# A change to a kernel

A Trainium2 kernel in raw Bass. Each change is traced through the code before it is run; then its result is given, and at the end why.

## The inputs

From the reference program:

~~~python
D_MODEL = 1024
BATCH = 1
SEQ = 512
DEPTH = 1
CHUNK = 64
A_HEADS = D_MODEL // 128
A_HEAD_DIM = 64
A_LEFT_CHUNKS = 8
A_BAND = A_LEFT_CHUNKS + 1
A_MAX_REL = 128
B_HEADS = D_MODEL // 128
B_Q_LORA = D_MODEL // 4
B_KV_LORA = D_MODEL // 8
B_NOPE = 64
B_ROPE = 32
B_V_DIM = 64
B_QK_DIM = B_NOPE + B_ROPE
ROPE_THETA = 10000.0
Q_BLOCK = 128
A_WIDTH = A_HEADS * A_HEAD_DIM
B_WIDTH = B_HEADS * B_V_DIM
D_MIX = A_WIDTH + B_WIDTH
IN_COLS = 3 * A_WIDTH + B_Q_LORA + B_KV_LORA + B_ROPE
D_FF = ((8 * D_MODEL // 3 + 127) // 128) * 128
EPS = 1e-6
NEG_INF = -1e30
CONV_WIDTH = D_MODEL // 2
RWKV_WIDTH = D_MODEL - CONV_WIDTH
RWKV_HEAD = 64
RWKV_HEADS = RWKV_WIDTH // RWKV_HEAD
CONV_K = 31
DECAY_LORA = 64
A_LORA = 64
GATE_LORA = 160
D_FF_2 = 2816
FFN_CONV_K = 3
N_RWKV_IN = 3 * RWKV_WIDTH + DECAY_LORA + A_LORA + GATE_LORA
N_IN = 2 * CONV_WIDTH + N_RWKV_IN
RMS_EPS = 1e-6
LN_EPS = 1e-5
LNX_EPS = 64e-5
_drawn_inputs = setup_inputs
def setup_inputs(seed=0):
    out = dict(first_inputs(seed))
    for name, value in second_inputs(seed + 1).items():
        if name != "x":
            out[name + "_2"] = value
    return out
def setup_inputs(seed=0):
    import zlib
    import numpy as np
    out = dict(_drawn_inputs(seed))
    spreads = {}
    factors = {'mix_norm': 4.59,
     'a_q_norm': 8.0,
     'a_k_norm': 8.0,
     'b_q_lat_norm': 8.0,
     'b_kv_lat_norm': 7.97,
     'b_q_nope_norm': 8.0,
     'b_q_rope_norm': 8.0,
     'b_k_nope_norm': 8.0,
     'b_k_rope_norm': 8.0,
     'ffn2_norm': 2.696,
     'mix_pre_g_2': 2.737,
     'mix_post_g_2': 3.769,
     'conv_dw_b_2': 7.093,
     'conv_ln_g_2': 15.96,
     'conv_ln_b_2': 37.096,
     'w2_2': 5.873,
     'k_k_2': 39.82,
     'k_a_2': 3.992,
     'lnx_g_2': 18.68,
     'lnx_b_2': 50.85,
     'ffn_pre_g_2': 2.869,
     'ffn_post_g_2': 4.144,
     'ffn_dw_b_2': 7.506}
    for name, (base, spread) in spreads.items():
        noise = np.random.default_rng([zlib.crc32(name.encode()), seed]).standard_normal(out[name].shape)
        drawn = base * np.exp(spread * noise) if base else spread * noise
        out[name] = __import__('jax').numpy.asarray(drawn.astype(out[name].dtype))
    for name, factor in factors.items():
        out[name] = (out[name] * factor).astype(out[name].dtype)
    return out
~~~

## The kernel

This version passes the check below. Parts that the changes do not touch are left out, as marked.

~~~python
from contextlib import ExitStack
import numpy as np
import concourse.bass as bass
from concourse import mybir
P = 128
T = 512
NT = T // P
D = 1024
KD = D // P
DFF = 2816
KF = DFF // P
CH = 64
NC = T // CH
RING = 4
# ... lines 15 to 20 left out
F32 = mybir.dt.float32
F32R = mybir.dt.float32r
ALU = mybir.AluOpType
ACT = mybir.ActivationFunctionType
AXX = mybir.AxisListType.X
SLABS = [("gu1", 2 * KF), ("down1", 24), ("in1", 16), ("uq", 2), ("ukv", 1), ("out1", 8),
         ("gu2", 2 * KF), ("down2", 24), ("in2", 23), ("out2", 8), ("up", 2 * KF), ("down3", 24)]
def starts(items):
    at, n = {}, 0
    for name, count in items:
        at[name] = n
        n += count
    return at, n
SLAB_AT, N_SLABS = starts(SLABS)
N_LOADS = -(-N_SLABS // RING) * RING
VEC_COLS = [("ffn1_norm", 8), ("mix_norm", 8), ("a_q_norm", 1), ("a_k_norm", 1), ("b_q_lat_norm", 2),
            ("b_kv_lat_norm", 1), ("b_q_nope_norm", 1), ("b_q_rope_norm", 1), ("b_k_nope_norm", 1),
            ("b_k_rope_norm", 1), ("ffn2_norm", 8), ("final_norm", 8), ("ada_b", 48),
            ("mix_pre_g", 8), ("mix_post_g", 8), ("conv_w", 4 * CONV_K), ("conv_b", 4),
            ("conv_ln_g", 4), ("conv_ln_b", 4), ("mu", 15), ("w0", 4), ("a0", 4), ("k_k", 4),
            ("k_a", 4), ("r_k", 4), ("lnx_g", 4), ("lnx_b", 4), ("ffn_pre_g", 8), ("ffn_post_g", 8),
            ("ffn_dw_w", 3 * 2 * KF), ("ffn_dw_b", 2 * KF)]
VEC_AT, N_VEC = starts(VEC_COLS)
BOTH_COLS = [("ident", 128), ("head2", 2), ("ones", 1)]
BLOCK1_COLS = [("head4", 4), ("quarter", 1), ("swap", 128)]
BLOCK2_COLS = [("eye64", 64), ("su", 64), ("iu", 64), ("niu", 64), ("np0", 64), ("nq0", 64),
               ("off32", 64), ("off64", 64), ("center", 128), ("block", 128), ("mean512", 128), ("keep", 512)]
BOTH_AT, N_BOTH = starts(BOTH_COLS)
BLOCK1_AT, N_BLOCK1 = starts(BLOCK1_COLS)
BLOCK2_AT, N_BLOCK2 = starts(BLOCK2_COLS)
HI_AT = {"ffn1": 0, "mix": 1, "ffn2": 2, "mixpre": 3, "ffnpre": 4}
SCALED_AT = {"mixpre": 0, "mixpost": 1, "ffnpre": 2, "ffnpost": 3}
NORMS = ["ffn1", "mix", "ffn2", "mixpre", "mixpost", "ffnpre", "ffnpost"]
LATE = ["ffn1", "mix", "ffn2"]
SUMMED = [n for n in NORMS if n != "ffnpre"]
RK_STEPS = ["tv", "tk tb tq", "ar+p0", "mr+mt", "q0", "q1 p1", "x", "p2+r1", "q2", "r2 q3", "r3", "rt1", "y1", "r4",
            "rt2", "y2", "r5", "w+z", "g+rho", "hd", "y", "d"]
def recurrence_plan():
    plan, made, unit = {}, 0, 0
    first = RK_STEPS.index("q0") + 1
    order = [(0, step) for step in RK_STEPS[:-1]] + [(1, step) for step in RK_STEPS[:first]] + [(0, RK_STEPS[-1])] + \
        [(1, step) for step in RK_STEPS[first:]]
    for half, step in order:
        for g in range(2):
            for item in step.split():
                parts = item.split("+")
                unit += unit % 2 if len(parts) == 2 else 0
                made += 1
                for i, name in enumerate(parts):
                    plan[half, name, g] = (made, unit % 6, i, len(parts))
                unit += len(parts)
    return plan
RK_PLAN = recurrence_plan()
LORA = [(G, i, 4 + i) for G in range(4) for i in range(2)] + [(G, 2, 4 + n % 2) for n, G in enumerate((0, 1, 3, 2))]
LORA_AT = {(G, i): n + 1 for n, (G, i, _) in enumerate(LORA)}
IN1_ORDER = [0, 1, 2, 3, 4, 5, "uq0", 6, 7, "uq1", 8, 9, "ukv", 10, 11, 12, 13, 14, 15]
IN1_POS = {unit: SLAB_AT["in1"] + i for i, unit in enumerate(IN1_ORDER)}
IN1_FROM = [SLAB_AT["in1"] + u if isinstance(u, int) else SLAB_AT["uq"] + ("uq0", "uq1", "ukv").index(u) for u in IN1_ORDER]
IN1_NAMES = ["cq0", "cq1", "ckv0", "kr0"] + [f"qa{j}" for j in range(4)] + [f"ka{j}" for j in range(4)]
LATENTS = {"uq0": ["qn0", "qn1", "qn2"], "uq1": ["qn3", "qr0", "qr1"],
           "ukv": ["kn0", "kn1", "kn2", "kn3", "vb0", "vb1", "vb2", "vb3"]}
MADE, NORMED = {}, {}
for _unit in IN1_ORDER[:15]:
    for _name in LATENTS.get(_unit, [IN1_NAMES[_unit]] if isinstance(_unit, int) else []):
        MADE[_name] = len(MADE)
        if _name[:2] != "vb":
            NORMED[_name] = len(NORMED)
NORM_GROUP = {name: max(i - 1, 0) for name, i in NORMED.items()}
N_HEAD_NORMS = len(NORMED) - 1
def names_of(unit):
    return LATENTS.get(unit, [IN1_NAMES[unit]] if unit in range(12) else [])
SUMS_AFTER = {"kr0": ["cq0", "cq1"], "qa0": ["ckv0", "kr0"], "qn0": ["qa0"], "qa2": ["qa1", "qn0"], "qa3": ["qn1", "qn2"],
              "qn3": ["qa2"], "ka0": ["qa3", "qn3"], "ka1": ["qr0", "qr1"], "kn1": ["ka0"], "ka2": ["ka1"],
              "ka3": ["kn0", "kn1", "kn2"], "va0": ["kn3"], "va1": ["ka2", "ka3"]}
LOGS_AFTER = {"ckv0": ["cq1"], "qa0": ["ckv0", "kr0"], "qa1": ["qa0"], "qa2": ["qa1", "qn0"], "qa3": ["qn1"],
              "qn3": ["qn2", "qa2"], "ka0": ["qa3", "qn3"], "ka1": ["qr0"], "kn2": ["qr1", "ka0"], "kn3": ["ka1"],
              "ka3": ["kn0", "kn1", "kn2"], "va": ["kn3", "ka2", "ka3"]}
ROOTS_AFTER = {"kr0": ["cq1"], "qa0": ["ckv0", "kr0"], "qn2": ["qa0"], "qa2": ["qa1", "qn0"], "qn3": ["qn1"],
               "qr1": ["qn2", "qa2"], "ka0": ["qa3", "qn3"], "kn2": ["qr0", "qr1", "ka0"], "kn3": ["ka1"],
               "ka3": ["kn0", "kn1", "kn2"], "va": ["kn3", "ka2", "ka3"]}
LOWS_AFTER = {"cq1": ["cq0", "cq1"], "ckv0": ["ckv0"], "kr0": ["kr0"], "qa0": ["qa0"], "qn0": ["qa1"], "qn2": ["qn0", "qn1", "qn2"],
              "qa2": ["qa2"], "qa3": ["qa3"], "qr0": ["qn3"], "qr1": ["qr0", "qr1"], "ka0": ["ka0"], "ka1": ["ka1"],
              "vb3": ["kn0", "kn1", "kn2"], "ka2": ["kn3"], "ka3": ["ka2", "ka3"]}
APPLIED_AFTER = {"kr0": ["cq0", "cq1"], "qn1": ["ckv0"], "qa2": ["kr0", "qa0"], "qa3": ["qa1", "qn0"], "qr1": ["qn1"],
                 "ka0": ["qn2", "qa2"], "ka1": ["qa3", "qn3"], "vb3": ["qr0", "qr1", "ka0"], "ka3": ["ka1"],
                 "va": ["kn0", "kn1", "kn2", "kn3", "ka2", "ka3"]}
def constants():
    p = np.arange(P)
    t = np.arange(CH)
    s = p[:, None] % CH
    c = {
        "ident": np.eye(P), "swap": np.eye(P)[:, (p // 32) * 32 + (p + 16) % 32],
        "head2": p[:, None] // 64 == np.arange(2), "head4": p[:, None] // 32 == np.arange(4),
        "ones": np.ones((P, 1)), "quarter": p[:, None] < 32,
        "eye64": s == t, "su": s < t, "iu": s <= t, "niu": -1.0 * (s <= t),
        "np0": -1.0 * ((s < t) & (s // 16 == t // 16)), "nq0": -1.0 * ((s > t) & (s // 16 == t // 16)),
        "off32": (s // 32 == t // 32) & (s // 16 > t // 16),
        "off64": s // 32 > t // 32,
        "keep": np.broadcast_to(np.arange(T) % CH != 0, (P, T)),
        "block": p[:, None] // 64 == p[None, :] // 64,
        "center": np.eye(P) - (p[:, None] // 64 == p[None, :] // 64) / 64.0,
        "mean512": np.full((P, P), 1.0 / 512),
    }
    tables = [np.ascontiguousarray(np.concatenate([np.asarray(c[k]).astype(np.float32) for k, _ in cols], 1))
              for cols in (BOTH_COLS, BLOCK1_COLS, BLOCK2_COLS)]
    inv = (1.0 / (np.float32(10000.0) ** (np.arange(0, 32, 2, dtype=np.float32) / np.float32(32)))).astype(np.float32)
    ang = (np.arange(T, dtype=np.float32)[:, None] * inv[None, :]).astype(np.float32)
    j = p % 16
    sign = np.where(p % 32 < 16, -1.0, 1.0)[:, None]
    rope = np.stack([np.cos(ang).T[j], np.sin(ang).T[j] * sign], 1).astype(np.float32)
    return (*tables, np.ascontiguousarray(rope))
def build(nc, x_in, slabs, ada_in, vec_in, both_in, block1_in, block2_in, rope_in, relb_in, lora_in, g2b_in,
          y_out):
    ctx = ExitStack()
    with ctx:
        base = -(-nc.sbuf_base // 64) * 64
        cursor = [base]
        def place(name, cols, dt=F32, offset=None):
            if offset is None:
                offset = cursor[0]
                cursor[0] += -(-4 * cols // 64) * 64
            return nc.alloc_sbuf_tensor_at(name, [P, cols], dt, offset=offset)
        def tiles(t, n, w=T):
            return t[:, 0:n * w].rearrange("p (n w) -> p n w", n=n)
        xT_t = place("xT", KD * T)
        h_at = cursor[0]
        hi_t, lo_t = place("h_hi", KD * T, F32R), place("h_lo", KD * T, F32R)
        w_at = cursor[0]
        wraw_t, whi_t = place("w_raw", RING * SLAB), place("w_hi", RING * SLAB, F32R)
        wlo_t = place("w_lo", RING * SLAB, F32R, offset=w_at)
        adaw_t, silc_t = place("adaw", 2 * SLAB), place("silc", SLAB)
        tmp_at = cursor[0]
        tmp_t = place("tmp", 6 * T)
        tmp_r = place("tmp_r", 6 * T, F32R, offset=tmp_at)
        vec_t, both_t = place("vec", N_VEC), place("both", N_BOTH)
        block_at = cursor[0]
        block2_t = place("block2", N_BLOCK2)
        block1_t = place("block1", N_BLOCK1, offset=block_at)
        mod_t, small_t = place("mod", 48 + 32), place("small", 256)
        g2b_at = cursor[0]
        g2b_t = place("g2b", T)
        masks_t = place("masks", 3 * P, F32R, offset=g2b_at)
        ones_t = masks_t[:, :].bitcast(F32)
        arena = cursor[0]
        acth_t, actl_t = place("act_hi", KF * T, F32R), place("act_lo", KF * T, F32R)
        assert cursor[0] <= nc.sbuf_usable_end, (cursor[0], nc.sbuf_usable_end)
        xT, h_hi, h_lo = tiles(xT_t, KD), tiles(hi_t, KD), tiles(lo_t, KD)
        w_raw, w_hi, w_lo = (tiles(t, RING, SLAB) for t in (wraw_t, whi_t, wlo_t))
        tmp, tmp_r = tiles(tmp_t, 6), tiles(tmp_r, 6)
        masks = {n: masks_t[:, P * i:P * i + P] for i, n in enumerate((64, 32, 128))}
        act_hi, act_lo = tiles(acth_t, KF), tiles(actl_t, KF)
        def slot(name, at, n, dt=F32, w=T):
            assert at * T + n * w <= 2 * KF * T, name
            return tiles(place(name, n * w, dt, offset=arena + 4 * T * at), n, w)
        qa, ka, qn, kn = slot("qa", 0, 4), slot("ka", 4, 4), slot("qn", 8, 4), slot("kn", 12, 4)
        qr, kr, va = slot("qr", 16, 2), slot("kr", 18, 1), slot("va", 19, 4)
        cq, ckv = slot("cq", 23, 2), slot("ckv", 25, 1)
        cq_hi, cq_lo = slot("cq_hi", 26, 2, F32R), slot("cq_lo", 28, 2, F32R)
        ckv_hi, ckv_lo = slot("ckv_hi", 30, 1, F32R), slot("ckv_lo", 31, 1, F32R)
        rope, vb, relb = tmp[:, 0:2, :], slot("vb", 34, 4), slot("relb", 40, 4)
        adaw, silc = tiles(adaw_t, 2, SLAB), silc_t[:, :]
        probT = slot("probT_even", 23, 2), slot("probT_odd", 38, 2)
        hi_spare, rs_spare = slot("hi_spare", 38, 2, F32R), slot("rs_spare", 32, 1)
        square_hi = [tmp_r[:, 4, :], tmp_r[:, 5, :], hi_spare[:, 0, :], hi_spare[:, 1, :]]
        square_of = [(tmp[:, b, :], square_hi[b], tmp_r[:, b, :]) for b in range(4)]
        prob, maskb = slot("prob", 25, 8), slot("maskb", 33, 1)
        arena_t = place("in_arena", 2 * KF * T, offset=arena)
        in_arena = tiles(arena_t, 2 * KF)
# ... lines 189 to 235 left out
        def S(name):
            if name not in sems:
                sems[name] = ctx.enter_context(nc.semaphore(name))
            return sems[name]
        def by_feature(e, c):
            return e, c
        def by_token(e, c):
            return c % 2, 2 * (c // 2) + e
        def block_of(m, lies, e, g, c):
            p, n = lies(e, c)
            return m[CH * p:CH * p + CH, g, CH * n:CH * n + CH]
        def two_blocks(m, first, apart, lies, e, g, c):
            p, n = lies(e, c)
            both = m[CH * p:CH * p + CH, first:first + 2 * apart, :].rearrange("p (n d) w -> p n d w", n=2)
            return both[:, :, g, CH * n:CH * n + CH]
        def slab_of_shift(m):
            return m if m < 3 else m + 8
        def shift_rows(m):
            return slice(0, 32) if m == 2 else slice(0, P)
        def conv_slab(j):
            return 3 + 2 * j
        def mu_of(m):
            return m if m < 3 else m + (2, 2, -2, -2, 0, 0)[(m - 3) % 6]
        def slab_source(n):
            if SLAB_AT["in1"] <= n < SLAB_AT["out1"]:
                return IN1_FROM[n - SLAB_AT["in1"]]
            m = n - SLAB_AT["in2"]
            if 3 <= m < conv_slab(4):
                return n + 12
            if conv_slab(4) <= m < 23:
                return SLAB_AT["in2"] + mu_of(m - 8)
            return n
        def shift_tile(m):
            if m < 3:
                return (lora_act[:, 0, :], lora_act[:, 1, :], lora_act2[0:32, :])[m]
            half, i = divmod(m - 3, 6)
            return (rk_k, rk_r, rk_v)[i // 2][:, 2 * half + i % 2, :]
        taps = [(k, 0) for k in range(14)] + [(k - 14 * j, j) for k in range(14, 31) for j in range(2)] + \
            [(k - 17 * (j - 1), j) for k in range(17, 31) for j in (1, 2)] + \
            [(k - 14 * (j - 2), j) for k in range(14, 31) for j in (2, 3)] + [(k, 3) for k in range(17, 31)]
        tap_at = {tap: n + 1 for n, tap in enumerate(taps)}
        taps_in2 = 100
        last_in_bank = [max(k for k, i in taps[:taps_in2] if i == j) for j in range(4)]
        conv_sum = [bank[b] for b in (6, 7, 4, 5)]
        def tap_sum(k, j):
            return conv_sum[j] if 0 <= k < last_in_bank[j] else conv_out[:, j, :]
        def tap_source(k, j):
            return conv_in[:, j, 2 + k:2 + k + T]
        def made_at(half, name, g):
            _, b, part, parts = RK_PLAN[half, name, g]
            if parts == 1:
                return bank[b].rearrange("p (c t) -> p c t", c=NC)
            return bank_pair[b // 2][:, :].rearrange("p (c n t) -> p c n t", c=NC, n=2)[:, :, part, :]
        def head(name):
            j = int(name[-1])
            return {"cq": (cq, vec("b_q_lat_norm", j), 256), "ck": (ckv, vec("b_kv_lat_norm"), 128),
                    "kr": (kr, vec("b_k_rope_norm"), 32), "qa": (qa, gain_q[:, 0:1], 64), "ka": (ka, vec("a_k_norm"), 64),
                    "qn": (qn, gain_q[:, 1:2], 64), "qr": (qr, gain_q[:, 2:3], 32), "kn": (kn, vec("b_k_nope_norm"), 64),
                    "vb": (vb, None, None)}[name[:2]]
        def head_tile(name):
            return head(name)[0][:, int(name[-1]), :]
        def head_bank(name):
            return bank[4 + NORM_GROUP[name] % 4]
        def pair_step(t):
            p, qb = divmod(t, NT)
            return p, qb, P * (qb + 1)
        def of_step(columns, t):
            return columns[:, 2 * (t % 4):2 * (t % 4) + 2]
        def values_bank(p):
            return 6 if p < 4 or p % 2 else 7
        def rows(m, g=slice(None)):
            return m[:, g, :].rearrange("p (c t) -> p c t", c=NC)
        def every_chunk(t64):
            return t64.unsqueeze(1).to_broadcast([P, NC, CH])
        block = ctx.enter_context(nc.Block())
        @block.sync
        def _(sp):
            for dst, src in ((both_t, both_in), (vec_t, vec_in)):
                sp.dma_start(dst[:, :], src).then_inc(S("tables_in"), 16)
            for h in range(2):
                sp.dma_start(xT[:, 4 * h:4 * h + 4, :], x_in[:, 4 * h:4 * h + 4, :]).then_inc(S(f"x_in{h}"), 16)
                for r in (2 * h, 2 * h + 1):
                    sp.dma_start(w_raw[:, r, :], slabs[r]).then_inc(S(f"w_raw_in{r}"), 16)
            sp.dma_start(block1_t[:, :], block1_in).then_inc(S("block1_in"), 16)
            reordered, after = SLAB_AT["in2"] // RING, -(-SLAB_AT["out2"] // RING)
            in1, out1 = SLAB_AT["in1"] // RING, -(-SLAB_AT["out1"] // RING)
            with sp.Fori(1, in1) as i:
                for r in range(RING):
                    sp.wait_ge(S("slab_done"), i * RING + (r + 1 - RING))
                    sp.dma_start(w_raw[:, r, :], slabs[i * RING + r]).then_inc(S(f"w_raw_in{r}"), 16)
            for n in range(in1 * RING, out1 * RING):
                sp.wait_ge(S("slab_done"), n + 1 - RING)
                sp.dma_start(w_raw[:, n % RING, :], slabs[slab_source(n)]).then_inc(S(f"w_raw_in{n % RING}"), 16)
            with sp.Fori(out1, reordered) as i:
                for r in range(RING):
                    sp.wait_ge(S("slab_done"), i * RING + (r + 1 - RING))
                    sp.dma_start(w_raw[:, r, :], slabs[i * RING + r]).then_inc(S(f"w_raw_in{r}"), 16)
            for n in range(reordered * RING, after * RING):
                sp.wait_ge(S("slab_done"), n + 1 - RING)
                sp.dma_start(w_raw[:, n % RING, :], slabs[slab_source(n)]).then_inc(S(f"w_raw_in{n % RING}"), 16)
            with sp.Fori(after, N_LOADS // RING) as i:
                for r in range(RING):
                    sp.wait_ge(S("slab_done"), i * RING + (r + 1 - RING))
                    sp.dma_start(w_raw[:, r, :], slabs[i * RING + r]).then_inc(S(f"w_raw_in{r}"), 16)
            for j in range(KD):
                sp.wait_ge(S(("x_even", "x_odd")[j % 2]), 4 + j // 2 + 1)
                sp.dma_start(y_out[:, j, :], xT[:, j, :]).then_inc(S("y_out"), 16)
            sp.wait_ge(S("y_out"), 16 * KD)
        @block.gpsimd
        def _(pool):
            def split(n, r, loads):
                pool.wait_ge(S(f"w_raw_in{r}"), loads)
                pool.nop(nofuse=True)
                nc.gpsimd.tensor_scalar(w_hi[:, r, :], w_raw[:, r, :], 1.0, 1.0, ALU.mult, ALU.mult).then_inc(S("w_hi"), 1)
                pool.wait_ge(S("w_hi"), n + 1)
                nc.gpsimd.tensor_tensor(w_lo[:, r, :], w_raw[:, r, :], w_hi[:, r, :], ALU.subtract).then_inc(S("w_split"), 1)
            def normalise(t):
                _, _, L = pair_step(t)
                pool.wait_ge(S("row_recip"), t + 1)
                for e in range(2):
                    p = prob[:, 2 * (t % 4) + e, 0:L]
                    nc.gpsimd.tensor_scalar(p, p, of_step(row_sum, t)[:, e:e + 1], None, ALU.mult).then_inc(S("probs_normed"), 1)
            def add(name, src):
                for j in range(1, KD, 2):
                    pool.wait_ge(S("norm_t"), 8 * SCALED_AT[name] + j + 1)
                    nc.gpsimd.tensor_tensor(xT[:, j, :], xT[:, j, :], src[:, j, :], ALU.add).then_inc(S("x_odd"), 1)
            nc.gpsimd.memset(ones_t[:, 0:2 * P], 0.0).then_inc(S("masks_made"), 1)
            nc.gpsimd.memset(ones_t[:, 2 * P:3 * P], 1.0).then_inc(S("masks_made"), 1)
            pool.wait_ge(S("masks_made"), 2)
            for i, w in enumerate((64, 32)):
                for a in range(0, P, w):
                    nc.gpsimd.memset(ones_t[a:a + w, P * i + a:P * i + a + w], 1.0).then_inc(S("masks_made"), 1)
                    pool.wait_ge(S("masks_made"), 3 + 2 * i + a // w)
            pool.wait_ge(S("w_split"), RING)
            before = SLAB_AT["out1"] // RING
            with pool.Fori(1, before) as i:
                for r in range(RING):
                    split(i * RING + r, r, i * 16 + 16)
            for n in range(before * RING, SLAB_AT["out1"] + 3):
                split(n, n % RING, 16 * (n // RING + 1))
            nc.gpsimd.memset(maskb[:, 0, :], 0.0).then_inc(S("masks_made"), 1)
            pool.wait_ge(S("masks_made"), 9)
            nc.gpsimd.memset(maskb[0:CH, 0, T - CH:T], -1e30).then_inc(S("masks_made"), 1)
            for t in range(8 * NT):
                normalise(t)
            for n in range(SLAB_AT["out1"] + 3, (before + 2) * RING):
                split(n, n % RING, 16 * (n // RING + 1))
            added = (SLAB_AT["up"] + 3) // RING
            with pool.Fori(before + 2, added) as i:
                for r in range(RING):
                    split(i * RING + r, r, i * 16 + 16)
            for n in range(added * RING, (added + 1) * RING):
                if n == SLAB_AT["up"] + 3:
                    add("mixpost", mid_a)
                split(n, n % RING, 16 * (n // RING + 1))
            with pool.Fori(added + 1, N_LOADS // RING) as i:
                for r in range(RING):
                    split(i * RING + r, r, i * 16 + 16)
            add("ffnpost", mid_h)
        @block.tensor
        def _(pe):
            mm = nc.tensor.matmul
            def passes(out, hi, lo, rhs_hi, rhs_lo, start, stop):
                mm(out, hi, rhs_hi, start=start, stop=False, skip_group_check=True)
                mm(out, hi, rhs_lo, start=False, stop=False, skip_group_check=True)
                return mm(out, lo, rhs_hi, start=False, stop=stop, skip_group_check=True)
            def product(out, n, r, act_h, act_l, ks=range(KD), first=0, start=True, stop=True, wait_k=None, at_slab=0):
                pe.wait_ge(S("w_split"), n + 1)
                for i, k in enumerate(ks):
                    if wait_k is not None:
                        wait_k(k)
                    w = slice(P * (at_slab + i), P * (at_slab + i) + P)
                    hi, lo = w_hi[:, r, w], w_lo[:, r, w]
                    a, b = start and i == 0, stop and i == len(ks) - 1
                    last = passes(out, hi, lo, act_h[:, first + k, :], act_l[:, first + k, :], a, b)
                return last
            def first_two(at, wait_k, wait_bank, late=None):
                for k in range(KD):
                    if late == "mix" and k == 5:
                        norm_stats(late)
                    for n in range(2):
                        if k == 0:
                            wait_bank(n)
                            pe.wait_ge(S("w_split"), at + n + 1)
                        if n == 0:
                            wait_k(k)
                        w, r = slice(P * k, P * k + P), (at + n) % RING
                        last = passes(bank[n], w_hi[:, r, w], w_lo[:, r, w], h_hi[:, k, :], h_lo[:, k, :], k == 0, k == KD - 1)
                        if k == KD - 1:
                            last.then_inc(S("slab_done"), 1)
                if late == "mix":
                    norm_spread(late)
                elif late:
                    norm_stats(late)
# ... lines 430 to 473 left out
            def gate_up(name, o, norm):
                at = SLAB_AT[name]
                def pair(i, u, late=None):
                    pe.wait_ge(S("ff_product"), i * 2 + (o + u + 1))
                    for m in range(2):
                        n = 2 * u + m
                        product(bank[n], i * 4 + (at + n), (at + n) % RING, h_hi, h_lo).then_inc(S("slab_done"), 1)
# ... lines 481 to 487 left out
            def down(name, o, done, done_at, norm):
                at = SLAB_AT[name]
                for m in range(KD):
                    if m >= 4:
                        pe.wait_ge(S(done), done_at + m - 3)
# ... lines 493 to 496 left out
                    for s, (k0, k1) in enumerate(DOWN_CUT):
                        n = at + 3 * m + s
                        wait_k = (lambda k: pe.wait_ge(S("act_lo"), o + 3 + k)) if m == 0 else None
                        product(bank[m % 4], n, n % RING, act_hi, act_lo, ks=range(k0, k1), start=s == 0, stop=s == 2,
                                wait_k=wait_k).then_inc(S("slab_done"), 1)
# ... lines 502 to 515 left out
            def head_stat(name):
# ... lines 517 to 527 left out
                mm(head_bank(name), mask, hi, start=name != "cq1", stop=False, skip_group_check=True)
                mm(head_bank(name), mask, lo, start=False, stop=name != "cq0", skip_group_check=True).then_inc(S("hd_stat"), 1)
            def latent(name, unit, i):
                n = IN1_POS[unit]
                r, out = n % RING, bank[MADE[name] % 4]
                if i == 0:
                    pe.wait_ge(S("w_split"), n + 1)
# ... lines 535 to 543 left out
                last.then_inc(S("slab_done" if name == LATENTS[unit][-1] else "latent_mm"), 1)
            first_two(SLAB_AT["in1"], after_norm("mix"), lambda n: pe.wait_ge(S("x_new"), 5 + n), "mix")
            for unit in IN1_ORDER[2:]:
                n = IN1_POS[unit]
                if unit in LATENTS:
                    for i, name in enumerate(LATENTS[unit]):
                        latent(name, unit, i)
                        for done in SUMS_AFTER.get(name, []):
                            head_stat(done)
                elif unit < 12:
# ... lines 554 to 556 left out
                    product(bank[m % 4], n, n % RING, h_hi, h_lo).then_inc(S("slab_done"), 1)
                    for name in SUMS_AFTER.get(IN1_NAMES[unit], []):
                        head_stat(name)
                else:
                    pe.wait_ge(S("w_split"), n + 1)
# ... lines 562 to 566 left out
                    last.then_inc(S("slab_done"), 1)
                    for name in SUMS_AFTER.get(f"va{unit - 12}", []):
# ... lines 569 to 645 left out
            for k in (6, 7):
                pe.wait_ge(S("o_lo"), k + 1)
                for m in range(3):
                    last = product(bank[m], at + m, (at + m) % RING, h_hi, h_lo, ks=(k,), start=False, stop=k == 7, at_slab=k)
                    if k == 7:
                        last.then_inc(S("slab_done"), 1)
            for m in range(3, KD):
                if m >= 4:
                    pe.wait_ge(S("x_new"), 8 + m - 3)
                product(bank[m % 4], at + m, (at + m) % RING, h_hi, h_lo).then_inc(S("slab_done"), 1)
# ... lines 656 to 658 left out
            def project(m):
# ... lines 660 to 666 left out
                product(bank[m % 4], at + m, (at + m) % RING, h_hi, h_lo).then_inc(S("slab_done"), 1)
# ... lines 668 to 919 left out
            for m in range(NT):
                product(bank[m], at + m, (at + m) % RING, h_hi, h_lo, ks=range(4, 8), start=False, at_slab=4,
                        wait_k=(lambda k: pe.wait_ge(S("mix_split"), k + 1)) if m == 0 else None)\
                    .then_inc(S("slab_done"), 1)
            for m in range(4, KD):
                pe.wait_ge(S("mid_a"), m - 3)
                product(bank[m % 4], at + m, (at + m) % RING, h_hi, h_lo).then_inc(S("slab_done"), 1)
# ... lines 927 to 931 left out
            def up_pair(i, u):
                for m in range(2):
                    n = 2 * u + m
                    pe.wait_ge(S("taps"), i * 4 + (n + 1))
                    product(bank[n], i * 4 + (at + n), (at + n) % RING, h_hi, h_lo).then_inc(S("slab_done"), 1)
# ... lines 937 to 943 left out
        def _(act):
            f = nc.scalar.activation
            def norm_squares(name, src, wait=None):
# ... lines 947 to 977 left out
                else:
                    for j in range(KD):
                        if name == "ffn2" and j == KD - 1:
                            act.wait_ge(S("slab_done"), SLAB_AT["out1"] + KD)
# ... lines 982 to 1022 left out
            act.wait_ge(S("slab_done"), SLAB_AT["in1"])
# ... lines 1024 to 1041 left out
            for name in NORMED:
                head_square(name)
                head_roots(LOGS_AFTER.get(name, []), ROOTS_AFTER.get(name, []))
# ... lines 1045 to 1077 left out
            act.wait_ge(S("slab_done"), SLAB_AT["gu2"])
# ... lines 1079 to 1088 left out
            def raw_in(m):
                n, r = slab_of_shift(m), shift_rows(m)
                act.wait_ge(S("slab_done"), SLAB_AT["in2"] + n + 1)
# ... lines 1092 to 1094 left out
            def gate_in(j):
                act.wait_ge(S("slab_done"), SLAB_AT["in2"] + conv_slab(j) + 2)
# ... lines 1097 to 1102 left out
            def inverse_root(first, eps, scale, done):
                for g in range(2):
                    f(bank[6 + g][:, :], bank[6 + g][:, :], ACT.Ln, bias=eps, scale=scale).then_inc(S("root_ln"), 1)
                for g in range(2):
                    act.wait_ge(S("root_ln"), N_HEAD_NORMS + first + g + 1)
                    f(bank[6 + g][:, :], bank[6 + g][:, :], ACT.Exp, scale=-0.5).then_inc(S(done), 1)
# ... lines 1109 to 1225 left out
            with act.Fori(0, KF // 2) as i:
                for u in range(2):
                    act.wait_ge(S("up_product"), i * 2 + (u + 1))
                    for m in range(2):
                        n = 2 * u + m
                        act.wait_ge(S("slab_done"), i * 4 + (SLAB_AT["up"] + n + 1))
# ... lines 1232 to 1238 left out
        def _(dve):
# ... lines 1240 to 1317 left out
            def gate_up(name, o):
                at = SLAB_AT[name]
                with dve.Fori(0, KF // 2) as i:
                    for u in range(2):
                        dve.wait_ge(S("slab_done"), i * 4 + (at + 2 * u + 2))
# ... lines 1323 to 1330 left out
                        hidden(i, u, o, "ff_product")
                        modulation(i * 2 + (o + u), i * 16 + (8 * o + 16), u)
            def modulation(a, loads, u):
                dve.wait_ge(S(f"ada_in{u}"), loads)
                v.tensor_tensor_reduce(out=adaw[:, u, :], in0=adaw[:, u, :], in1=silc, scale=1.0, scalar=0.0,
                                       op0=ALU.mult, op1=ALU.add, accum_out=mod_sum).then_inc(S("ada_row"), 1)
                dve.wait_ge(S("ada_row"), a + 1)
                v.tensor_copy(mod_t[:, bass.ds(a, 1)], mod_sum).then_inc(S("ada_sum"), 1)
                dve.wait_ge(S("ada_sum"), a + 1)
            def gains_made():
                link(v.tensor_tensor(mod, mod, vec("ada_b", 0, 48), ALU.add))
                link(v.scalar_tensor_tensor(out=gs["mixpre"], in0=mod[:, 8:16], scalar=1.0, in1=vec("mix_pre_g", 0, 8),
                                            op0=ALU.add, op1=ALU.mult))
                v.tensor_tensor(gs["mixpre"], gs["mixpre"], vec("final_norm", 0, 8), ALU.mult)
                v.scalar_tensor_tensor(out=gs["ffnpre"], in0=mod[:, 32:40], scalar=1.0, in1=vec("ffn_pre_g", 0, 8),
                                       op0=ALU.add, op1=ALU.mult)
                v.tensor_tensor(gp["mixpost"], mod[:, 16:24], vec("mix_post_g", 0, 8), ALU.mult)
                v.tensor_tensor(gp["ffnpost"], mod[:, 40:48], vec("ffn_post_g", 0, 8), ALU.mult)
            def add_half(o, at, n_slabs, scale, norm):
                for m in range(KD):
                    sum_squares(norm, m - 1)
                    dve.wait_ge(S("slab_done"), at + n_slabs * (m + 1))
                    v.scalar_tensor_tensor(out=xT[:, m, :], in0=bank[m % 4][:, :], scalar=scale, in1=xT[:, m, :],
                                           op0=ALU.mult, op1=ALU.add).then_inc(S("x_new"), 1)
                    if norm == "mix":
                        if m:
                            late_lo(norm, m - 1)
            for name, n in (("ff_product", 2), ("act_lo", 2), ("taps", 4), ("up_product", 2)):
                for _ in range(n):
                    v.memset(small_t[:, 255:256], 0.0).then_inc(S(name), 1)
                    dve.wait_ge(S(name), _ + 1)
            dve.wait_ge(S("tables_in"), 32)
            for j in range(KD):
                if j % 4 == 0:
                    dve.wait_ge(S(f"x_in{j // 4}"), 16)
                late_lo("ffn1", j)
                if j % 2:
                    n = j // 2
                    dve.wait_ge(S("w_hi"), n + 1)
                    v.tensor_tensor(w_lo[:, n, :], w_raw[:, n, :], w_hi[:, n, :], ALU.subtract).then_inc(S("w_split"), 1)
            for j in range(1, 7):
                sum_squares("ffn1", j)
            late_rs("ffn1", tmp[:, 0, :])
            dve.wait_ge(S("silu_c"), 1)
            gate_up("gu1", 0)
            add_half(0, SLAB_AT["down1"], 3, 0.5, "mix")
            late_lo("mix", KD - 1)
            rs_copy = rs_spare[:, 0, :]
            late_rs("mix", rs_copy)
            def head_raw(name, unit):
                if unit not in LATENTS:
                    dve.wait_ge(S("slab_done"), IN1_POS[unit] + 1)
                    v.tensor_tensor(head_tile(name), bank[MADE[name] % 4], rs_copy, ALU.mult).then_inc(S("in1_raw"), 1)
                    return
                if name == LATENTS[unit][-1]:
                    dve.wait_ge(S("slab_done"), IN1_POS[unit] + 1)
                else:
                    latents_before = sum(len(LATENTS[u]) - 1 for u in list(LATENTS)[:list(LATENTS).index(unit)])
                    dve.wait_ge(S("latent_mm"), latents_before + LATENTS[unit].index(name) + 1)
                v.tensor_copy(head_tile(name), bank[MADE[name] % 4]).then_inc(S("in1_raw"), 1)
            def head_lo(name):
                square, hi, lo = square_of[NORMED[name] % 4]
                dve.wait_ge(S("hd_hi"), NORMED[name] + 1)
                v.tensor_tensor(lo, square, hi, ALU.subtract).then_inc(S("hd_lo"), 1)
            def head_apply(name):
                dve.wait_ge(S("hd_rs"), NORM_GROUP[name] + 1)
                t = head_tile(name)
                v.scalar_tensor_tensor(out=t, in0=t, scalar=head(name)[1], in1=head_bank(name),
                                       op0=ALU.mult, op1=ALU.mult).then_inc(S("hd_applied"), 1)
            def split_latent(src, hi, lo):
                link(v.tensor_copy(hi, src))
                v.tensor_tensor(lo, src, hi, ALU.subtract).then_inc(S("cq_split"), 1)
            link(v.tensor_scalar(gain_q[:, 0:1], vec("a_q_norm"), 64.0 ** -0.5, None, ALU.mult))
            link(v.tensor_scalar(gain_q[:, 1:2], vec("b_q_nope_norm"), 96.0 ** -0.5, None, ALU.mult))
            link(v.tensor_scalar(gain_q[:, 2:3], vec("b_q_rope_norm"), 96.0 ** -0.5, None, ALU.mult))
            for unit in IN1_ORDER[:16]:
                names = names_of(unit)
                for name in names:
                    head_raw(name, unit)
                    if name == "qa0":
                        dve.wait_ge(S("hd_applied"), 2)
                        for k in range(2):
                            split_latent(cq[:, k, :], cq_hi[:, k, :], cq_lo[:, k, :])
                    for low in LOWS_AFTER.get(name, []):
                        head_lo(low)
                    for done in APPLIED_AFTER.get(name, []):
                        head_apply(done)
                    if name == "qn2":
                        dve.wait_ge(S("hd_applied"), 3)
                        split_latent(ckv[:, 0, :], ckv_hi[:, 0, :], ckv_lo[:, 0, :])
            for done in APPLIED_AFTER["va"]:
                head_apply(done)
            for t in (2, 3, 0, 1):
                dve.wait_ge(S("slab_done"), SLAB_AT["out1"])
                v.tensor_scalar(va[:, t, :], bank[(t + 2) % 4], n_rs[:, t:t + 1], None, ALU.mult).then_inc(S("in1_raw"), 1)
            def late_norm(j):
                k = j - 10
                m = (qr[:, 0, :], qr[:, 1, :], kr[:, 0, :])[k]
                if k == 0:
                    dve.wait_ge(S("rope_in"), 32)
                dve.wait_ge(S("swapped"), k + 1)
                link(v.tensor_tensor(m, m, rope[:, 0, :], ALU.mult))
                link(v.tensor_tensor(tmp[:, 4, :], bank[7], rope[:, 1, :], ALU.mult))
                v.tensor_tensor(m, m, tmp[:, 4, :], ALU.add).then_inc(S("roped"), 1)
                dve.wait_ge(S("roped"), k + 1)
            def score_max(t):
                p, _, L = pair_step(t)
                for e in range(2):
                    dve.wait_ge(S("scores"), 2 * t + e + 1)
                    b = 2 * (p % 2) + e
                    if p < 4 and t % NT == 0:
                        dve.wait_ge(S(f"relb_in{p % 2}"), 32 * (p // 2 + 1))
                    if t == 4 * NT:
                        dve.wait_ge(S("masks_made"), 10)
                    if t >= 4:
                        dve.wait_ge(S(f"turned{e}"), t - 3)
                    added = relb[:, b, T - L:T] if p < 4 else maskb[:, 0, T - L:T]
                    last = v.tensor_tensor_reduce(out=prob[:, 2 * (t % 4) + e, 0:L], in0=bank[2 * (t % 2) + e][:, 0:L],
                                                  in1=added, scale=1.0, scalar=LOWEST, op0=ALU.add, op1=ALU.max,
                                                  accum_out=of_step(row_max, t)[:, e:e + 1])
                link(last)
                v.tensor_scalar(of_step(row_nmax, t), of_step(row_max, t), -1.0, None, ALU.mult).then_inc(S("row_nmax"), 1)
            def row_recip(t):
                dve.wait_ge(S("probs"), 2 * t + 2)
                v.reciprocal(of_step(row_sum, t), of_step(row_sum, t)).then_inc(S("row_recip"), 1)
            def keep_turned(t):
                _, _, L = pair_step(t)
                dve.wait_ge(S("turned1"), t + 1)
                if t >= 2:
                    dve.wait_ge(S("values"), t - 1)
                v.tensor_copy(probT[t % 2][:, 1, 0:L], bank[5][:, 0:L]).then_inc(S("probT1"), 1)
            def out_lo(p):
                dve.wait_ge(S("o_hi"), p + 1)
                v.tensor_tensor(h_lo[:, p, :], bank[values_bank(p)][:, :], h_hi[:, p, :], ALU.subtract).then_inc(S("o_lo"), 1)
            for i in range(8 * NT + 4):
                if i < 8 * NT:
                    score_max(i)
                if 0 <= i - 3 < 8 * NT:
                    keep_turned(i - 3)
                if i >= 4 and (i - 4) % NT == 3:
                    out_lo((i - 4) // NT)
                if 1 <= i <= 8 * NT:
                    row_recip(i - 1)
                if 11 <= i <= 13:
                    late_norm(i - 1)
            add_half(8, SLAB_AT["out1"], 1, 1.0, "ffn2")
            for j in range(KD):
                late_lo("ffn2", j)
            late_rs("ffn2", tmp[:, 0, :])
            gate_up("gu2", KF)
            for a in range(2 * KF, 48):
                modulation(a, 16 * (a // 2 + 1), a % 2)
            gains_made()
            add_half(16, SLAB_AT["down2"], 3, 0.5, "mixpre")
            dve.wait_ge(S("block1_in"), 32)
            norm_split("mixpre", gs["mixpre"])
            v.tensor_scalar(keep_mu, vec("mu", 0, 15), -1.0, 1.0, ALU.mult, ALU.add).then_inc(S("keep_mu"), 1)
            link(v.tensor_scalar(omka, vec("k_a", 0, 4), -1.0, 1.0, ALU.mult, ALU.add))
            def shifted(m):
                r, dst = shift_rows(m), shift_tile(m)
                dve.wait_ge(S("in2_raw"), m + 1)
                v.scalar_tensor_tensor(out=dst[:, 1:T], in0=bank[slab_of_shift(m) % 4][r, 0:T - 1], scalar=vec("mu", mu_of(m))[r, :],
                                       in1=dst[:, 1:T], op0=ALU.mult, op1=ALU.add).then_inc(S("in2_shifted"), 1)
            def move(name, half, g, ins):
                dve.wait_ge(S("rk_mm"), RK_PLAN[half, name, g][0])
                ins(made_at(half, name, g)).then_inc(S("rk_" + name), 1)
# ... lines 1497 to 1530 left out
            done = [0]
            def convolve(n):
                for k, j in taps[done[0]:done[0] + n]:
# ... lines 1534 to 1543 left out
                done[0] += n
            def convolve_to(n):
                convolve(max(n - done[0], 0))
# ... lines 1547 to 1704 left out
            for m in range(KD):
                dve.wait_ge(S("slab_done"), SLAB_AT["out2"] + m + 1)
# ... lines 1707 to 1727 left out
            for m in range(KD):
                dve.wait_ge(S("slab_done"), SLAB_AT["down3"] + 3 * (m + 1))
# ... lines 1730 to 1816 left out
~~~

## The check

Each version is built for the chip and then run in the instruction-level simulator with its race detector on. The run must end, and the outputs must be finite and agree with the reference within bounds. A version can fail by a data race, a semaphore race, a deadlock, NaN or inf, wrong values, a read of memory that it has not written, or a refusal by the build. The simulator fills memory that was never written with NaN and refuses most reads of bytes that still belong to an earlier tile.

## Change 1, to the kernel above

~~~diff
--- before.py
+++ after.py
@@ -321,21 +321,21 @@
             in1, out1 = SLAB_AT["in1"] // RING, -(-SLAB_AT["out1"] // RING)
             with sp.Fori(1, in1) as i:
                 for r in range(RING):
-                    sp.wait_ge(S("slab_done"), i * RING + (r + 1 - RING))
+                    sp.wait_ge(S("w_split"), i * RING + (r + 1 - RING))
                     sp.dma_start(w_raw[:, r, :], slabs[i * RING + r]).then_inc(S(f"w_raw_in{r}"), 16)
             for n in range(in1 * RING, out1 * RING):
-                sp.wait_ge(S("slab_done"), n + 1 - RING)
+                sp.wait_ge(S("w_split"), n + 1 - RING)
                 sp.dma_start(w_raw[:, n % RING, :], slabs[slab_source(n)]).then_inc(S(f"w_raw_in{n % RING}"), 16)
             with sp.Fori(out1, reordered) as i:
                 for r in range(RING):
-                    sp.wait_ge(S("slab_done"), i * RING + (r + 1 - RING))
+                    sp.wait_ge(S("w_split"), i * RING + (r + 1 - RING))
                     sp.dma_start(w_raw[:, r, :], slabs[i * RING + r]).then_inc(S(f"w_raw_in{r}"), 16)
             for n in range(reordered * RING, after * RING):
-                sp.wait_ge(S("slab_done"), n + 1 - RING)
+                sp.wait_ge(S("w_split"), n + 1 - RING)
                 sp.dma_start(w_raw[:, n % RING, :], slabs[slab_source(n)]).then_inc(S(f"w_raw_in{n % RING}"), 16)
             with sp.Fori(after, N_LOADS // RING) as i:
                 for r in range(RING):
-                    sp.wait_ge(S("slab_done"), i * RING + (r + 1 - RING))
+                    sp.wait_ge(S("w_split"), i * RING + (r + 1 - RING))
                     sp.dma_start(w_raw[:, r, :], slabs[i * RING + r]).then_inc(S(f"w_raw_in{r}"), 16)
             for j in range(KD):
                 sp.wait_ge(S(("x_even", "x_odd")[j % 2]), 4 + j // 2 + 1)
@@ -344,6 +344,7 @@
         @block.gpsimd
         def _(pool):
             def split(n, r, loads):
+                pool.wait_ge(S("slab_done"), n + (1 - RING))
                 pool.wait_ge(S(f"w_raw_in{r}"), loads)
                 pool.nop(nofuse=True)
                 nc.gpsimd.tensor_scalar(w_hi[:, r, :], w_raw[:, r, :], 1.0, 1.0, ALU.mult, ALU.mult).then_inc(S("w_hi"), 1)
~~~

### Trace

1. The diff, hunk by hunk.
   - Hunk 1, `block.sync`: five slab-load loops change the semaphore waited on before `sp.dma_start(w_raw[:, r, :], ...)` from `slab_done` to `w_split`. The thresholds stay the same: `i * RING + (r + 1 - RING)`, or `n + 1 - RING`. It touches the four `w_raw` slots and `w_raw_in0..3`.
   - Hunk 2, `split` on gpsimd: adds `pool.wait_ge(S("slab_done"), n + (1 - RING))` ahead of the `w_raw_in{r}` wait. It touches `w_hi` and `w_lo` slot `r`, and adds no new buffer.

2. Who counts `w_split`? For slabs 0 to 3 the DVE does: `v.tensor_tensor(w_lo[:, n, :], w_raw[:, n, :], w_hi[:, n, :], ALU.subtract).then_inc(S("w_split"), 1)` at j = 1, 3, 5, 7. The pool then runs `pool.wait_ge(S("w_split"), RING)` and counts on from 4, one per slab. Two engines increment it, but the pool begins only after the fourth DVE increment. So value n+1 means slab n has been split. No semaphore race shows here.

3. Who counts `slab_done`? PE counts it, one per slab, on the last matmul of the slab (`product(...).then_inc(S("slab_done"), 1)`, and `last.then_inc` in `first_two`). Value n+1 means PE is through with slab n.

4. Hunk 2's wait, by numbers. For n = 4 it is slab_done >= 1, for n = 5 it is >= 2, and for n = 100 it is >= 97. Slab n-4 must have been multiplied before `w_hi` slot `r` is overwritten. Could it hang? For slab n-4 PE waits for `w_split` >= n-3, and that split precedes split n. No cycle appears in the printed lines. In the `Fori`, `n` is `i * RING + r`, so the argument is a loop expression plus -3, the same form as the SP waits.

5. Does hunk 2 protect everything the load overwrites? It protects `w_hi`, since only `split` writes that after the first four slabs. The load itself writes `w_raw`. Whether anything else lives in those bytes is decided by placement.

6. Placement: `w_at = cursor[0]`, then `wraw_t, whi_t = place("w_raw", RING * SLAB), place("w_hi", RING * SLAB, F32R)`, then `wlo_t = place("w_lo", RING * SLAB, F32R, offset=w_at)`. `w_raw` takes its offset from the cursor, which is `w_at`. So `w_lo` and `w_raw` cover the same bytes, and both are cut by `tiles(t, RING, SLAB)`: slot r of one is slot r of the other. SLAB's value is in lines left out, but equal offset, count and width suffice.

7. Therefore the split subtracts in place, and after `w_split` reaches n+1 the slot holds `w_lo` of slab n, which PE has yet to read: `mm(out, lo, rhs_hi, ...)` in `passes`, with `lo = w_lo[:, r, w]`, after `pe.wait_ge(S("w_split"), n + 1)`.

8. First trip of SP's first loop: i = 1, r = 0, threshold 4 + 0 + 1 - 4 = 1. SP issues the load of slab 4 into slot 0 when `w_split` >= 1. The wait printed in `product` and `first_two` for slab 0 is `w_split` >= 1 too. The load and PE's reads of `w_lo[:, 0, :]` are released by the same increment.

9. Does any other line order them? The load's only waits on SP are `w_split` and SP's own earlier issues. The pool's new `slab_done` >= 1 wait sits after the load, guarding the split rather than the DMA. PE has no wait that would hold the DMA back, and the load touches nothing PE signals first. The Trainium skill says engines run their own streams and meet only through semaphores, so nothing orders the DMA write after the matmul reads.

10. Middle trip: n = 100 in slot 0 waits `w_split` >= 97, meaning slab 96 split; slab 96's matmuls need that same 97. Last loop trips have the same shape. The overlap recurs at every reload.

11. The other direction: the load also follows the split's read of `w_raw` and write of `w_lo`, because the subtract carries the increment. That side is ordered.

12. Weighing. The fault is the unordered DMA write into `w_raw` slot r against PE's reads of `w_lo` slot r, first at slab 4 against slab 0. It is missing order on every schedule. Wrong sums could follow on a chip, while the race detector sees the pair during the run. No hang or build objection was found. The forecast is a data race in SBUF.

Verdict before the run: it fails with a data race (chance of passing: 3 in 100).

### Result

The version failed with a data race.

~~~text
RaceCondition: Single-core race (core 0)
WRITE(w_raw_52) without proper synchronization with prior op READ(w_lo_54) which is PE instruction #3, but this WRITE is only synchronized with PE instructions through #0. The current op is SDMA packets on HWDGE queue of SP (qSPDynamicHW) engines 0,1,2,3,4,5,6,7,8,9,10,11,12,13,14,15 (#9 on engine 0).
Prior Instruction I-720 :  PE Matmult out=[dt.float32@banks0_set:[[1024, 128], [1, 512]]] in=[dt.float32r@h_hi_50_set:[[4096, 128], [1, 512]], dt.float32r@w_lo_54_set:[[4096, 128], [1, 128]]] start_tensor_calc=False stop_tensor_calc=False tile_size=(128, 128) tile_position=(0, 0) 
Current Instruction I-120 :  SP DMACopy out=[dt.float32@w_raw_52_set:[[4096, 128], [1, 1024]], R64[SP_bcreg0_lo:SP_bcreg0_hi]] in=[dt.float32@in_slabs_set:R[SP_tmp_118][[1024, 128], [1, 1024]], R64[SP_bcreg0_lo:SP_bcreg0_hi]] queue=qSPDynamicHW mode=Copy oob_is_err=True cce_op=AluOpType.bypass single_packet=False ant_dge_precooked=True  update:S[w_raw_in0]+=16
~~~

## Why change 1 failed

Another version passed the same check. Against the failing version (the hunks that bear on the fault; 2 others are left out):

~~~diff
--- before.py
+++ after.py
@@ -321,21 +321,21 @@
             in1, out1 = SLAB_AT["in1"] // RING, -(-SLAB_AT["out1"] // RING)
             with sp.Fori(1, in1) as i:
                 for r in range(RING):
-                    sp.wait_ge(S("w_split"), i * RING + (r + 1 - RING))
+                    sp.wait_ge(S("slab_done"), i * RING + (r + 1 - RING))
                     sp.dma_start(w_raw[:, r, :], slabs[i * RING + r]).then_inc(S(f"w_raw_in{r}"), 16)
             for n in range(in1 * RING, out1 * RING):
-                sp.wait_ge(S("w_split"), n + 1 - RING)
+                sp.wait_ge(S("slab_done"), n + 1 - RING)
                 sp.dma_start(w_raw[:, n % RING, :], slabs[slab_source(n)]).then_inc(S(f"w_raw_in{n % RING}"), 16)
             with sp.Fori(out1, reordered) as i:
                 for r in range(RING):
-                    sp.wait_ge(S("w_split"), i * RING + (r + 1 - RING))
+                    sp.wait_ge(S("slab_done"), i * RING + (r + 1 - RING))
                     sp.dma_start(w_raw[:, r, :], slabs[i * RING + r]).then_inc(S(f"w_raw_in{r}"), 16)
             for n in range(reordered * RING, after * RING):
-                sp.wait_ge(S("w_split"), n + 1 - RING)
+                sp.wait_ge(S("slab_done"), n + 1 - RING)
                 sp.dma_start(w_raw[:, n % RING, :], slabs[slab_source(n)]).then_inc(S(f"w_raw_in{n % RING}"), 16)
             with sp.Fori(after, N_LOADS // RING) as i:
                 for r in range(RING):
-                    sp.wait_ge(S("w_split"), i * RING + (r + 1 - RING))
+                    sp.wait_ge(S("slab_done"), i * RING + (r + 1 - RING))
                     sp.dma_start(w_raw[:, r, :], slabs[i * RING + r]).then_inc(S(f"w_raw_in{r}"), 16)
             for j in range(KD):
                 sp.wait_ge(S(("x_even", "x_odd")[j % 2]), 4 + j // 2 + 1)
@@ -344,7 +344,6 @@
         @block.gpsimd
         def _(pool):
             def split(n, r, loads):
-                pool.wait_ge(S("slab_done"), n + (1 - RING))
                 pool.wait_ge(S(f"w_raw_in{r}"), loads)
                 pool.nop(nofuse=True)
                 nc.gpsimd.tensor_scalar(w_hi[:, r, :], w_raw[:, r, :], 1.0, 1.0, ALU.mult, ALU.mult).then_inc(S("w_hi"), 1)
~~~

The message reports a write to `w_raw` unordered after a PE read of `w_lo`. By the code the two names are the same bytes: `w_raw` is placed at the cursor value saved as `w_at`, and `wlo_t` is placed with `offset=w_at`, with the same length and the same slot cut. The split subtracts in place, so from then on slot r holds the low part that `passes` reads as `lo`.

In the failing version the load of slab 4 into slot 0 waits `w_split` >= 1. PE's matmuls on slab 0 wait for that same value, so one increment frees both. I-120 updates `w_raw_in0`, hence slot 0; the read is PE instruction #3, likely the first lo pass of slab 0, while the write is ordered only through PE #0.

The added `slab_done` wait in `split` is on the pool queue, so it holds back the split's own writes to `w_hi` and `w_lo`, not the load of that same slab, which SP issues.

The repair puts `slab_done` back in all five load loops, so the load follows the last matmul of the slab. That is a cure, and it also covers `w_hi`, since `split` waits for the load; the wait removed from `split` is then not needed.

The rule comes from the code and the message. The Trainium skill's architecture page says engines meet only through semaphores, so a chip could overwrite low parts before PE reads them (not run).

The trace in hindsight. Steps 6 to 8 decided it: `w_raw` and `w_lo` share bytes, and `w_split` >= 1 releases both the load of slab 4 and the matmuls of slab 0. The message confirms slot 0 and the `w_lo` operand.

No step's conclusion is found false. Step 9 is loose in one phrase: the pool's new wait does not come after the load, since it stands before the `w_raw_in{r}` wait on another queue; that it does not hold the DMA is right. The thresholds recount: 4 + 0 + 1 - 4 = 1, and for n = 100 both 97s hold. Step 6 did not need the value of SLAB, which is left out; the message prints a slot width of 1024 and a row of 4096, which fits RING = 4.

Step 4's finding of no cycle stays open, because the run stopped at the race. Step 12's wrong sums are not run either.

To carry over. When a change frees a load earlier by swapping the semaphore it waits on, look up every tensor placed on any of the destination's bytes, and check that the new semaphore covers the last reader of each alias, not just the reader of the named buffer.
